# A change to a kernel

A Trainium2 kernel in Tile. Each change is traced through the code before it is run; then its result is given, and at the end why.

## The inputs

From the reference program:

~~~python
D_MODEL = 2048
BATCH = 1
SEQ = 256
DEPTH = 1
CHUNK = 64
SB_HEADS = 8
SB_HEAD_DIM = 128
SB_WIDTH = SB_HEADS * SB_HEAD_DIM
Q_BLOCK = 128
SGU_GROUPS = 8
SGU_GROUP_DIM = 128
SGU_WIDTH = SGU_GROUPS * SGU_GROUP_DIM
SGU_BLOCK = 128
N_BRANCHES = 2
IN_COLS = 3 * SB_WIDTH + 2 * SGU_WIDTH + N_BRANCHES * D_MODEL
N_GROUPS = 4
EXPERTS_PER_GROUP = 8
N_EXPERTS = N_GROUPS * EXPERTS_PER_GROUP
TOP_K_INNER = 2
D_EXPERT = 512
EXPERT_BLOCK = 128
LN_EPS = 1e-5
DEEPNORM_ALPHA = (2.0 * DEPTH) ** 0.25
DEEPNORM_BETA = (8.0 * DEPTH) ** -0.25
kernel_name = "chunk_causal_hybrid_sb_sgu_hmoe_deepnorm"
_drawn_inputs = setup_inputs
def setup_inputs(seed: int = 0) -> dict:
    key = jax.random.key(seed)
    ks = jax.random.split(key, 24)
    f32 = jnp.float32
    d = D_MODEL
    def nrm(k, shape, scale):
        return jax.random.normal(k, shape, f32) * scale
    return {
        "x": nrm(ks[0], (BATCH, SEQ, d), 1.0),
        "c": nrm(ks[1], (BATCH, d), 1.0),
        "w_ada": nrm(ks[2], (DEPTH, d, 6 * d), d ** -0.5),
        "b_ada": nrm(ks[3], (DEPTH, 6 * d), 0.01),
        "w_in": nrm(ks[4], (DEPTH, d, IN_COLS), d ** -0.5),
        "sgu_w": nrm(ks[5], (DEPTH, SGU_GROUPS, SGU_BLOCK, SGU_BLOCK), 0.5 * SGU_BLOCK ** -0.5),
        "sgu_b": 1.0 + nrm(ks[6], (DEPTH, SGU_GROUPS, SGU_BLOCK), 0.02),
        "sgu_ln_g": 1.0 + nrm(ks[7], (DEPTH, SGU_WIDTH), 0.02),
        "sgu_ln_b": nrm(ks[8], (DEPTH, SGU_WIDTH), 0.02),
        "w_proj_a": nrm(ks[9], (DEPTH, SB_WIDTH, d), SB_WIDTH ** -0.5),
        "w_proj_b": nrm(ks[10], (DEPTH, SGU_WIDTH, d), SGU_WIDTH ** -0.5),
        "w_out": nrm(ks[11], (DEPTH, d, d), DEEPNORM_BETA * d ** -0.5),
        "ln1_g": 1.0 + nrm(ks[12], (DEPTH, d), 0.02),
        "ln1_b": nrm(ks[13], (DEPTH, d), 0.02),
        "w_group": nrm(ks[14], (DEPTH, d, N_GROUPS), d ** -0.5),
        "b_group": nrm(ks[15], (DEPTH, N_GROUPS), 0.01),
        "w_router": nrm(ks[16], (DEPTH, d, N_EXPERTS), d ** -0.5),
        "b_router": nrm(ks[17], (DEPTH, N_EXPERTS), 0.01),
        "w_gate": nrm(ks[18], (DEPTH, N_EXPERTS, d, D_EXPERT), d ** -0.5),
        "w_up": nrm(ks[19], (DEPTH, N_EXPERTS, d, D_EXPERT), d ** -0.5),
        "w_down": nrm(ks[20], (DEPTH, N_EXPERTS, D_EXPERT, d), DEEPNORM_BETA * D_EXPERT ** -0.5),
        "ln2_g": 1.0 + nrm(ks[21], (DEPTH, d), 0.02),
        "ln2_b": nrm(ks[22], (DEPTH, d), 0.02),
    }
def setup_inputs(seed=0):
    import zlib
    import numpy as np
    out = dict(_drawn_inputs(seed))
    spreads = {}
    factors = {'b_ada': 4.654,
     'sgu_b': 8.0,
     'sgu_ln_g': 36.078,
     'sgu_ln_b': 36.112,
     'b_group': 64.0,
     'b_router': 19.984,
     'ln2_g': 7.489,
     'ln2_b': 7.803}
    for name, (base, spread) in spreads.items():
        noise = np.random.default_rng([zlib.crc32(name.encode()), seed]).standard_normal(out[name].shape)
        drawn = base * np.exp(spread * noise) if base else spread * noise
        out[name] = __import__('jax').numpy.asarray(drawn.astype(out[name].dtype))
    for name, factor in factors.items():
        out[name] = (out[name] * factor).astype(out[name].dtype)
    return out
~~~

## The kernel

This version passes the check below. Parts that the changes do not touch are left out, as marked.

~~~python
import math
from contextlib import ExitStack
import concourse.bass as bass
import concourse.tile as tile
from concourse import mybir
from concourse._compat import with_exitstack
F32 = mybir.dt.float32
F32R = mybir.dt.float32r
I32 = mybir.dt.int32
AF = mybir.ActivationFunctionType
ALU = mybir.AluOpType
AX = mybir.AxisListType
D = 2048
KT = 16
NT = 2
T = 256
H = 8
G = 8
NE = 32
EPS = 1e-5
ALPHA = 2.0 ** 0.25
FAR = 1000.0
NST = 4
NW = 6
NM8 = 8
NMORE = 2
ADA3 = (2, 1, 0, 0, 1, 1, 0, 1, 1, 1)
ADAM = (1, 1, 1, 1, 1, 1, 1, 1, 2, 1, 1, 1, 1, 1, 1, 1)
ADAO = (1, 1, 1, 1)
PACE0 = (2, 2, 0, 0, 0, 0, 0, 0, 0, 0)
PACE1 = (1, 1, 1, 0, 1, 1, 1, 2, 1, 0)
PACE2 = (0, 2, 2, 1, 1, 0, 1, 1, 1, 0)
# ... lines 33 to 38 stand in the diff
    nc = tc.nc
    E = mybir.EngineType
    ctx.enter_context(tc.manual_schedule(engines={E.SP, E.Pool}))
    cp = ctx.enter_context(tc.tile_pool(name="consts", bufs=1))
    wk = ctx.enter_context(tc.tile_pool(name="work", bufs=1))
    ps = ctx.enter_context(tc.tile_pool(name="psum", bufs=1, space=bass.MemoryType.PSUM))
    V, S, P, TE = nc.vector, nc.scalar, nc.gpsimd, nc.tensor
    def m8(name, dt=F32):
        return wk.tile([128, D], dt, name=name, tag="m8", bufs=NM8)
    def w8(name, dt=F32):
        return wk.tile([128, D], dt, name=name, tag="w", bufs=NW)
    def k4(name, dt=F32):
        return wk.tile([128, 1024], dt, name=name, tag="k4", bufs=1)
    def k2(name, dt=F32):
        return wk.tile([128, 512], dt, name=name, tag="k2", bufs=4)
    def k1(name, dt=F32):
        return wk.tile([128, 256], dt, name=name, tag="k1", bufs=5)
    def pa(name):
        return ps.tile([128, 512], F32, name=name, tag="pa", bufs=4)
    def pb(name):
        return ps.tile([128, 512], F32, name=name, tag="pb", bufs=4)
    def blocks(t, n=4):
        return [t[:, 512 * i:512 * (i + 1)] for i in range(n)]
    def row_bcast(v):
        return bass.AP(tensor=v.tensor, offset=v.offset, ap=[[0, 128], [1, D]])
    ring = [cp.tile([128, D], F32, name=f"ring{i}") for i in range(NST)]
    at = [0]
    def chunk(src, cond=None):
        t = ring[at[0] % len(ring)]
        at[0] += 1
        dst = t if len(src.shape) == 2 else t.rearrange("p (a b) -> p a b", a=src.shape[1])
        if cond is None:
            nc.sync.dma_start(dst, src)
        else:
            nc.sync.dma_start(dst, src, cond=cond)
        return t
    cact = cp.tile([128, KT], F32, name="cact")
    S.dma_start(cact, c_t)
    bcol = cp.tile([128, 6 * KT], F32, name="bcol")
    S.dma_start(bcol, b_adac)
    brc = cp.tile([36, 1], F32, name="brc")
    S.dma_start(brc, b_r)
    lnc = cp.tile([128, 2, G], F32, name="lnc")
    S.dma_start(lnc, sgu_ln)
    wr = cp.tile([128, KT, 36], F32, name="wr")
    S.dma_start(wr, w_r)
    l1c = cp.tile([128, 3, KT], F32, name="l1c")
    S.dma_start(l1c[:, 0:2], ln1_c)
    ones = cp.tile([128, 128], F32, name="ones")
    V.memset(ones, 1.0)
    V.memset(l1c[:, 2:3], 1.0)
    before = cp.tile([128, 128], F32, name="before")
    P.affine_select(before, ones, [[1, 128]], ALU.is_gt, 0.0, base=0, channel_multiplier=-1)
    notbefore = cp.tile([128, 128], F32, name="notbefore")
    V.tensor_scalar(notbefore, before, -1.0, 1.0, op0=ALU.mult, op1=ALU.add)
    ident = cp.tile([128, 128], F32, name="ident")
    P.affine_select(ident, ones, [[1, 128]], ALU.is_equal, 0.0, base=0, channel_multiplier=-1)
    quart = cp.tile([128, 1], F32, name="quart")
    V.memset(quart, 0.0)
    for r in range(4):
        V.memset(quart[32 * r:32 * r + 1], 1.0)
    eps = cp.tile([128, 1], F32, name="eps")
    V.memset(eps, EPS)
    desc = cp.tile([128, 8], F32, name="desc")
    P.iota(desc, pattern=[[-1, 8]], base=8, channel_multiplier=0, allow_small_or_imprecise_dtypes=True)
    slotc = cp.tile([128, 11], F32, name="slotc")
    V.memset(slotc, -1.0)
    for r in range(4):
        P.iota(slotc[32 * r:32 * r + 32, 0:1], pattern=[[0, 1]], base=0, channel_multiplier=1,
               allow_small_or_imprecise_dtypes=True)
    for h in range(2):
        P.iota(slotc[64 * h:64 * h + 64, 1 + h:9:2], pattern=[[64, 4]], base=32, channel_multiplier=1,
               allow_small_or_imprecise_dtypes=True)
        P.iota(slotc[64 * h:64 * h + 64, 9 + h:10 + h], pattern=[[0, 1]], base=0, channel_multiplier=1,
# ... lines 113 to 120 stand in the diff
    ecol = cp.tile([32, 2], F32, name="ecol")
    P.iota(ecol, pattern=[[0, 2]], base=0, channel_multiplier=1, allow_small_or_imprecise_dtypes=True)
    V.memset(erow[:, 0:1], 1e6)
    V.memset(ecol[0:1, 1:2], 1e6)
    csg = cp.tile([128, KT], F32, name="csg")
    S.activation(csg, cact, AF.Silu)
    V.tensor_scalar(bcol[:, KT:2 * KT], bcol[:, KT:2 * KT], 1.0, None, op0=ALU.add)
    V.tensor_scalar(bcol[:, 4 * KT:5 * KT], bcol[:, 4 * KT:5 * KT], 1.0, None, op0=ALU.add)
    def stats(parts, name):
        st = wk.tile([128, 4, 6], F32, name=f"st_{name}", tag="st", bufs=4)
        for i, p in enumerate(parts):
            V.bn_stats(st[:, i], p)
        return moments(st, len(parts), name)
    def moments(st, n, name):
        mv = wk.tile([128, 4], F32, name=f"mv_{name}", tag="mv", bufs=4)
        V.bn_aggr(mv[:, 0:2], st[:, :n])
# ... lines 137 to 140 left out
    def turn_x():
        X = []
        for n in range(NT):
            t = m8(f"x{n}")
            nc.sync.dma_start(t, x[n * 128:(n + 1) * 128])
            X.append(t)
        for n in range(NT):
            mv = stats(blocks(X[n]), f"x{n}")
            V.tensor_scalar(X[n], X[n], mv[:, 0:1], mv[:, 2:3], op0=ALU.subtract, op1=ALU.mult)
        for kp in range(8):
            pt = pb(f"pt{kp}")
            for k in range(2):
                for n in range(NT):
                    TE.transpose(pt[:, k * 256 + n * 128:k * 256 + (n + 1) * 128],
                                 X[n][:, (2 * kp + k) * 128:(2 * kp + k + 1) * 128], ident)
            S.copy(nT[kp // 4][:, (kp % 4) * 512:(kp % 4 + 1) * 512], pt)
    def split(w):
        wh, wl = w8("wh", F32R), w8("wl", F32R)
        S.copy(wh, w)
        V.tensor_sub(wl, w, wh)
        return wh, wl
    def split_out(dh, dl, src):
        S.copy(dh, src)
        V.tensor_sub(dl, src, dh)
    def mm3(acc, lh, ll, rh, rl, first, last):
        TE.matmul(acc, lh, rh, start=first, stop=False)
        TE.matmul(acc, lh, rl, start=False, stop=False)
        TE.matmul(acc, ll, rh, start=False, stop=last)
    big = wk.tile([128, KT * SLOTS], F32R, name="hT", tag="big", bufs=1)
    hh, hl = big[:, :2 * D], big[:, 2 * D:4 * D]
    def hT(part, kt, c0=0, c1=256):
        return part[:, kt * 256 + c0:kt * 256 + c1]
    w_at = [0]
    def in_chunk():
        i = w_at[0]
        w_at[0] += 1
        return split(chunk(w_in[i]))
    def row_part(accs, parts, kts, w, c0, first, last):
        wh, wl = parts
        for k, kt in enumerate(kts):
            s = slice(k * w + c0, k * w + c0 + 512)
# ... lines 182 to 184 left out
    def col_part(accs, parts, kts, w, c0):
        wh, wl = parts
        for t in range(4):
            for k, kt in enumerate(kts):
                s = slice(k * w + c0 + t * 128, k * w + c0 + (t + 1) * 128)
                mm3(accs[t // 2][:, (t % 2) * 256:(t % 2 + 1) * 256], wh[:, s], wl[:, s], hT(hh, kt), hT(hl, kt),
                    k == 0, kt == kts[-1])
    def col_tile(name, parts=None):
        wh, wl = parts or in_chunk()
        acc = pa(name)[:, :256]
        for kt in range(KT):
            s = slice(kt * 128, (kt + 1) * 128)
            mm3(acc, wh[:, s], wl[:, s], hT(hh, kt), hT(hl, kt), kt == 0, kt == KT - 1)
        return acc
    cols = {n: cp.tile([128, KT], F32, name=n) for n in ("sh1", "sc1", "sh2", "sc2")}
    def ada_part(v, src, k0, wd):
        pg = pb(f"pg{v}")
        comp = k2(f"comp{v}")[:, :wd]
        for i, a in enumerate(src):
            w = chunk(a)
            for k in range(D // wd):
                kt = D // wd * i + k
                col, ws = csg[:, kt:kt + 1], w[:, wd * k:wd * (k + 1)]
# ... lines 208 to 240 left out
    def in_stage(kts):
        w = D // len(kts)
        first, last = kts[0] == 0, kts[-1] == KT - 1
        for kt in kts:
# ... lines 245 to 247 left out
        for dst in (None, sut, qT, kT_, vtv):
            for g in range(2):
                c0 = g * 512 % w
# ... lines 251 to 264 left out
    gate1, gate2 = [None], [None]
# ... lines 266 to 304 left out
    def grow(extra):
        nonlocal ring
        r = at[0] % len(ring)
        ring = ring[r:] + ring[:r] + extra
        at[0] = 0
    def shrink(gone):
        nonlocal ring
        r = at[0] % len(ring)
        ring = [t for t in ring[r:] + ring[:r] if not any(t is g for g in gone)]
        at[0] = 0
# ... lines 315 to 328 left out
    nc.sync.dma_start(bsg, bass.AP(tensor=sgu_b.tensor, offset=sgu_b.offset, ap=[[0, 128], [1, 1024]]))
# ... lines 330 to 393 left out
    def head_sum(b):
        for i in range(2):
            zs, sp = tall[b][i], tall[b][2 + i]
# ... lines 397 to 419 left out
    heads.enter_context(tc.manual_schedule(engines={E.PE, E.Activation, E.DVE}))
# ... lines 421 to 441 left out
    for sg in kept:
# ... lines 443 to 446 left out
    def mT(part, kt, c0=0, c1=256):
# ... lines 448 to 458 left out
        for b, (oh, ol, sg) in enumerate(((oah, oal, sa), (obh, obl, sb))):
# ... lines 460 to 468 left out
    big = wk.tile([128, KT * SLOTS], F32, name="tl", tag="big", bufs=1)
    t_ = [big[:, n * D:(n + 1) * D] for n in range(NT)]
# ... lines 471 to 482 left out
    st1 = [wk.tile([128, 4, 6], F32, name=f"st_t{n}", tag="st", bufs=4) for n in range(NT)]
    def residual(g, n, acc):
        s = slice(g * 512, (g + 1) * 512)
        y = k2("yt")
        V.tensor_mul(y, acc, g1[:, s])
        V.scalar_tensor_tensor(t_[n][:, s], t_[n][:, s], ALPHA, y, op0=ALU.mult, op1=ALU.add)
        V.bn_stats(st1[n][:, g], t_[n][:, s])
    plT = pb("plT")[:36, :256]
    def turn(kp):
        pt = pb(f"ptr{kp}")
        for k in range(2):
            for n in range(NT):
                TE.transpose(pt[:, k * 256 + n * 128:k * 256 + (n + 1) * 128],
                             t_[n][:, (2 * kp + k) * 128:(2 * kp + k + 1) * 128], ident)
        tT = k2("tT")
        S.copy(tT, pt)
        return tT
    def route(kp, tT):
        for k in range(2):
            kt = 2 * kp + k
            TE.matmul(plT, wr[:, kt], tT[:, k * 256:(k + 1) * 256], start=kt == 0, stop=kt == KT - 1)
    c4 = cp.tile([36, 4], F32, name="c4")
    rowc = cp.tile([128, 4, 36], F32, name="rowc")
    def fold_shift():
        pr0 = pb("pr0")
        for kt in range(KT):
            TE.matmul(pr0[:36, 0:1], wr[:, kt], cols["sh2"][:, kt:kt + 1], start=kt == 0, stop=kt == KT - 1)
        V.tensor_add(c4[:, 3:4], pr0[:36, 0:1], brc)
        V.tensor_mul(wr, wr, cols["sc2"][:, :, None].to_broadcast([128, KT, 36]))
    def fold_scale():
        pr1 = pb("pr1")
        for kt in range(KT):
            TE.matmul(pr1[:36, 0:3], wr[:, kt], l1c[:, :, kt], start=kt == 0, stop=kt == KT - 1)
        V.tensor_copy(c4[:, 0:3], pr1[:36, 0:3])
        V.tensor_mul(wr, wr, l1c[:, 1, :, None].to_broadcast([128, KT, 36]))
    def fold_rows():
        prc = pb("prc")
        for i in range(4):
            TE.transpose(prc[:, i * 64:i * 64 + 36], c4[:, i:i + 1].to_broadcast([36, 128]), ident[:36, :36])
        V.tensor_copy(rowc, prc[:, :256].rearrange("p (i e) -> p i e", i=4)[:, :, :36])
    for g in range(4):
        accs = [pa(f"y{g}{n}") for n in range(NT)]
        for q in range(4):
            wh, wl = split(chunk(w_o[g * 4 + q]))
            for n in range(NT):
                for k in range(4):
                    kt = 4 * q + k
                    s = slice(k * 512, (k + 1) * 512)
                    mm3(accs[n], mT(mh, kt, n * 128, n * 128 + 128), mT(ml, kt, n * 128, n * 128 + 128),
                        wh[:, s], wl[:, s], kt == 0, kt == KT - 1)
# ... lines 533 to 542 left out
                route(kp, turn(kp))
    ctx.enter_context(tc.manual_schedule(engines={E.PE, E.Activation, E.DVE}))
    xa = [w8(f"xa{n}") for n in range(NT)]
    nh = [m8(f"nh{n}", F32R) for n in range(NT)]
    nl = [m8(f"nl{n}", F32R) for n in range(NT)]
    nst = at[0] % NST
    ring = ring[nst:] + ring[:nst]
    ring += [w8(f"ringw{i}") for i in range(4)] + [m8(f"ringm{i}") for i in range(4)]
    at[0] = 0
    def sources(e):
        return [w_gu[e, c] for c in range(8)] + [w_down[e, j * 128:(j + 1) * 128] for j in range(4)]
    def load(src, cond=None, new=()):
        t = [chunk(a, None if c in new else cond) for c, a in enumerate(src)]
        return t[:8], t[8:]
    def some(i):
        return nc.sync.value_load(cnt[:1, CS + i:CS + i + 1], min_val=0, max_val=T) > 0
# ... lines 559 to 565 stand in the diff
        c = wk.tile([128, 8], F32, name=f"sc{n}", tag=f"sc{n}")
        V.scalar_tensor_tensor(xa[n], xa[n], mv[:, 2:3], l1b, op0=ALU.mult, op1=ALU.add, accum_out=c[:, 0:1])
        V.tensor_scalar(c[:, 1:2], c[:, 0:1], -1.0 / D, None, op0=ALU.mult)
        V.scalar_tensor_tensor(c[:, 6:7], mv[:, 0:1], -1.0, mv[:, 2:3], op0=ALU.mult, op1=ALU.mult)
        sc[n] = (mv, c)
    def norm_b(n):
        c = sc[n][1]
        S.activation(nh[n], xa[n], AF.Square, bias=c[:, 1:2], accum_out=c[:, 2:3])
        S.activation(c[:, 3:4], c[:, 2:3], AF.Sqrt, bias=eps, scale=1.0 / D)
    def norm_c(n):
        mv, c = sc[n]
        V.reciprocal(c[:, 4:5], c[:, 3:4])
        V.tensor_mul(c[:, 5:6], c[:, 1:2], c[:, 4:5])
    def normed(n, dst):
        c = sc[n][1]
        S.activation(dst, xa[n], AF.Identity, bias=c[:, 5:6], scale=c[:, 4:5])
    def part(n):
        mv, c = sc[n]
        V.scalar_tensor_tensor(tmp[:, n], rowc[:, 1], c[:, 6:7], rowc[:, 0], op0=ALU.mult, op1=ALU.add)
        V.scalar_tensor_tensor(tmp[:, n], rowc[:, 2], c[:, 1:2], tmp[:, n], op0=ALU.mult, op1=ALU.add)
        V.scalar_tensor_tensor(lg[:, n], pl[:, n * 64:n * 64 + 36], mv[:, 2:3], tmp[:, n], op0=ALU.mult, op1=ALU.add)
    def rt(shape, name):
        return wk.tile([128] + shape, F32, name=name, tag=name)
    lg = rt([NT, 36], "lg")
    pp = rt([2, NT, NE], "pp")
    rw = rt([2, NT, NE], "rw")
    tmp = pp.rearrange("p a n e -> p (a n e)")[:, :NT * 36].rearrange("p (n e) -> p n e", n=NT)
# ... lines 593 to 595 left out
    mvs.append(moments(st1[1], 4, "t1"))
# ... lines 597 to 601 left out
    lT = k1("lT")
    S.copy(lT[:36], plT)
    pl = pb("pl")
    for n in range(NT):
        TE.transpose(pl[:, n * 64:n * 64 + 36], lT[:36, n * 128:(n + 1) * 128], ident[:36, :36])
    ioslot = k2("ioslot")
    P.iota(ioslot, pattern=[[1, 512]], base=0, channel_multiplier=0, allow_small_or_imprecise_dtypes=True)
    norm_b(0)
    norm_a(1, mvs[1])
    norm_b(1)
    norm_c(0)
    part(0)
    part(1)
    c = sc[0][1]
    V.tensor_scalar(t_[0], xa[0], c[:, 1:2], c[:, 4:5], op0=ALU.add, op1=ALU.mult)
    norm_c(1)
# ... lines 618 to 625 stand in the diff
    V.memset(eh[:, 2:3], 0.0)
    def first_max(vals, w, name):
        m = rt([NT, 1], name + "m")
        V.tensor_reduce(m, vals, axis=AX.X, op=ALU.max)
        oh = rt([NT, w], name + "o")
        V.tensor_tensor(oh, vals, m.to_broadcast([128, NT, w]), op=ALU.is_equal)
        V.tensor_mul(oh, oh, desc[:, None, :w].to_broadcast([128, NT, w]))
        f = rt([NT, 1], name + "f")
        V.tensor_reduce(f, oh, axis=AX.X, op=ALU.max)
        V.tensor_tensor(oh, oh, f.to_broadcast([128, NT, w]), op=ALU.is_equal)
        return m, oh
    gl = lg[:, :, 0:4]
    gm, go = first_max(gl, 4, "g")
    gob = go[:, :, :, None].to_broadcast([128, NT, 4, 8])
    el = rw[:, 0].rearrange("p n (g e) -> p n g e", g=4)
    V.tensor_mul(el, lg[:, :, 4:36].rearrange("p n (g e) -> p n g e", g=4), gob)
    ig = rt([NT, 8], "ig")
    V.tensor_reduce(ig, el.rearrange("p n g e -> p n e g"), axis=AX.X, op=ALU.add)
    m1, o1 = first_max(ig, 8, "e1")
    ig2 = rt([NT, 8], "ig2")
    V.scalar_tensor_tensor(ig2, o1, -1e30, ig, op0=ALU.mult, op1=ALU.add)
    m2, o2 = first_max(ig2, 8, "e2")
    ee = rt([2, NT, NE], "ee")
    for k, o in ((0, o1), (1, o2)):
        V.tensor_tensor(ee[:, k].rearrange("p n (g e) -> p n g e", g=4), gob,
                        o[:, :, None, :].to_broadcast([128, NT, 4, 8]), op=ALU.mult)
    V.tensor_add(eh[:, 0:2], ee[:, 0], ee[:, 1])
    pcn = pb("pcn")[:NE, :128]
    for n in range(NT):
        TE.matmul(pcn, eh[:, n], ones, start=n == 0, stop=n == NT - 1)
    cntT = k1("cntT")[:NE, :128]
    V.tensor_copy(cntT, pcn)
    pk = pb("pk")
    TE.matmul(pk[:, :96], before, eh.rearrange("p a e -> p (a e)"), start=True, stop=False, skip_group_check=True)
    TE.matmul(pk[:, 32:64], ones, eh[:, 0], start=False, stop=False, skip_group_check=True)
    TE.matmul(pk[:, :96], cntT, before[:NE, None, :NE].to_broadcast([NE, 3, NE]), start=False, stop=True,
              skip_group_check=True)
    for n in range(NT):
        TE.matmul(pk[:, 96:128], ones, eh[:, n], start=n == 0, stop=n == NT - 1, skip_group_check=True)
    ge = rt([NT, 4], "ge")
    V.tensor_tensor(ge, gl, gm.to_broadcast([128, NT, 4]), op=ALU.subtract)
    S.activation(ge, ge, AF.Exp)
    w2 = rt([NT, 1], "w2")
    V.tensor_sub(w2, m2, m1)
    S.activation(w2, w2, AF.Exp)
    for n in range(NT):
        S.activation(xa[n], xa[n], AF.Copy, scale=ALPHA)
    pos = pk[:, :64].rearrange("p (n e) -> p n e", n=NT)
    for k in range(2):
        V.tensor_mul(pp[:, k], ee[:, k], pos)
    p2 = rt([2, NT], "p2")
    V.tensor_reduce(p2, pp, axis=AX.X, op=ALU.add)
    hot = k4("hot", F32R)
    for n in range(NT):
        ht = k2("ht")
# ... lines 681 to 696 stand in the diff
    V.scalar_tensor_tensor(kc[:, 0:1], cntT[:, 0:1], float(NE), ecol[:, 1:2], op0=ALU.mult, op1=ALU.subtract)
    V.tensor_tensor(srt[:, 0], pk[:NE, 64:96], ident[:NE, :NE], op=ALU.mult)
    V.tensor_scalar(kr, kr, kc[:, 0:1], None, op0=ALU.is_gt)
    V.tensor_reduce(kc[:, 2:3], srt[:, 0], axis=AX.X, op=ALU.add)
    V.tensor_reduce(kc[:, 1:2], kr, axis=AX.X, op=ALU.add)
    for j, v in ((1, kc[:, 2:3]), (0, cntT[:, 0:1]), (2, ecol[:, 0:1])):
        V.tensor_scalar(srt[:, j], place, kc[:, 1:2], v, op0=ALU.is_equal, op1=ALU.mult)
# ... lines 704 to 712 stand in the diff
        for n in range(NT):
            TE.matmul(pg, nh[n][:, s], hot[:, n * 512:(n + 1) * 512], start=n == 0, stop=False)
            TE.matmul(pg, nl[n][:, s], hot[:, n * 512:(n + 1) * 512], start=False, stop=n == NT - 1)
        if kt % 2:
            V.tensor_scalar(xs[:, kt, :512], pg, cols["sc2"][:, kt:kt + 1], cols["sh2"][:, kt:kt + 1], op0=ALU.mult,
                            op1=ALU.add)
        else:
            S.activation(xs[:, kt, :512], pg, AF.Identity, bias=cols["sh2"][:, kt:kt + 1],
                         scale=cols["sc2"][:, kt:kt + 1])
    rwe = k2("rwe")
    rwT = k2("rwT")
    def weights():
        pg_ = rt([NT, 1], "pgrp")
        V.tensor_reduce(pg_, ge, axis=AX.X, op=ALU.add)
        V.reciprocal(pg_, pg_)
        w1 = rt([NT, 1], "w1")
        V.tensor_scalar(w1, w2, 1.0, None, op0=ALU.add)
# ... lines 730 to 732 left out
        V.tensor_mul(pp[:, 0], ee[:, 0], w1.to_broadcast([128, NT, NE]))
        V.tensor_mul(pp[:, 1], ee[:, 1], w2.to_broadcast([128, NT, NE]))
        V.tensor_add(rw[:, 1], pp[:, 0], pp[:, 1])
        far = rt([NT, NE], "far")
        V.tensor_scalar(far, eh[:, 0:2], -FAR, FAR, op0=ALU.mult, op1=ALU.add)
        V.tensor_tensor(far, far, first[:, None, :].to_broadcast([128, NT, NE]), op=ALU.subtract)
        V.tensor_tensor(rw[:, 0], pos, far, op=ALU.add)
    def weights_turned():
        prt = pb("prt")
        for a in range(2):
            for n in range(NT):
                TE.transpose(prt[:32, a * 256 + n * 128:a * 256 + (n + 1) * 128], rw[:, a, n], ident)
        V.tensor_copy(rwe[:32], prt[:32, :])
        pro = pb("pro")
        TE.matmul(pro[:32], srt[:, 3], rwe[:32], start=True, stop=True)
        V.tensor_copy(rwT[:32], pro[:32, :])
    misc, y4 = m8("misc"), m8("y4")
    g64 = misc[:, :1024].rearrange("p (b c) -> p b c", b=2)
    xnb = [misc[:, 1024 + 512 * i:1536 + 512 * i].rearrange("p (k s) -> p k s", k=KT) for i in range(2)]
    ring[8:8] = [m8(f"ringl{i}") for i in range(2)]
    at[0] = 0
    def gate2_halves():
        for b in range(2):
            for h in range(2):
                j = 2 * b + h
                for r in range(2):
                    S.copy(g64[64 * h + 32 * r:64 * h + 32 * r + 32, b], gate2[0][32 * j:32 * j + 32, :])
    P.memset(y4, 0.0)
    xw = k4("xw").rearrange("p (k s) -> p k s", k=KT)
    def slot_rows(psl, col, sl=None):
        sl = k1("sl") if sl is None else sl
# ... lines 764 to 838 stand in the diff
        if rep == 128:
            lhs = lhs.to_broadcast([32, 128])
        else:
            t = k1("selt")[:32, :128]
            V.tensor_copy(t.rearrange("p (e s) -> p e s", s=rep), lhs[:, :, None].to_broadcast([32, c1 - c0, rep]))
            lhs = t
        TE.matmul(psl, lhs, rwT[:32], start=True, stop=True)
# ... lines 846 to 910 stand in the diff
                s = xa[n][:, 512 * b:512 * (b + 1)]
# ... lines 912 to 957 stand in the diff
    V.scalar_tensor_tensor(mv[:, 1], m12[:, 0], 1.0 / D, nsh, op0=ALU.mult, op1=ALU.add)
    V.tensor_scalar(mv[:, 0], m12[:, 0], 1.0 / D, None, op0=ALU.mult)
    V.tensor_mul(mv[:, 1], mv[:, 1], mv[:, 1])
    V.scalar_tensor_tensor(mv[:, 2], m12[:, 1], 1.0 / D, mv[:, 1], op0=ALU.mult, op1=ALU.subtract)
    S.activation(mv[:, 3], mv[:, 2], AF.Sqrt, bias=eps)
    for n in range(NT):
        for b in range(4):
            t = xa[n][:, 512 * b:512 * (b + 1)]
            V.scalar_tensor_tensor(t, t, mv[:, 0, n:n + 1], l2g[b], op0=ALU.subtract, op1=ALU.mult)
            if n == 0 and b == 0:
                V.reciprocal(mv[:, 3], mv[:, 3])
            V.scalar_tensor_tensor(t, t, mv[:, 3, n:n + 1], l2b[b], op0=ALU.mult, op1=ALU.add)
            if b % 2:
                nc.sync.dma_start(out[n * 128:(n + 1) * 128, 512 * b - 512:512 * (b + 1)],
                                  xa[n][:, 512 * b - 512:512 * (b + 1)])
def _lay(i):
# ... lines 974 to 977 left out
    def turned(c0, n):
        return w[:, c0:c0 + n * 128].reshape(16, 128, n, 128).transpose(2, 1, 0, 3).reshape(n, 128, 2048)
    def rows(m, c0, n):
        return m[:, c0:c0 + n * 512].reshape(4, 4, 128, n, 512).transpose(3, 0, 2, 1, 4).reshape(n * 4, 128, 2048)
# ... lines 982 to 984 left out
    first = np.stack([rows(w, c, 1) for c in (4096, 4608, 3072, 3584, 0, 512, 1024, 1536, 2048, 2560)], 1)[1:]
# ... lines 986 to 989 left out
    gu = np.stack([a("w_gate")[0], a("w_up")[0]], 2)
    gu = gu.reshape(32, 8, 2, 128, 2, 512).transpose(0, 1, 3, 2, 4, 5).reshape(32, 8, 128, 2048)
# ... lines 992 to 996 left out
    arrays = dict(
        x=a("x")[0], c_t=a("c")[0].reshape(16, 128).T, w_ada1=wa1, w_ada2=wa2, b_ada=a("b_ada")[0],
        b_adac=a("b_ada")[0].reshape(96, 128).T, w_in=w_in,
        sgu_wt=a("sgu_w")[0].transpose(2, 0, 1), sgu_b=a("sgu_b")[0],
        sgu_ln=np.stack([a("sgu_ln_g")[0], a("sgu_ln_b")[0]]).reshape(2, 8, 128).transpose(2, 0, 1),
        w_pr=pr, w_o=rows(a("w_out")[0], 0, 4), w_r=w_r,
        b_r=np.concatenate([a("b_group")[0], a("b_router")[0]])[:, None], w_gu=gu, w_down=a("w_down")[0],
        ln1_c=np.stack([a("ln1_b")[0].reshape(16, 128), a("ln1_g")[0].reshape(16, 128)]).transpose(2, 0, 1),
        ln1_g=a("ln1_g")[0], ln1_b=a("ln1_b")[0], ln2_g=a("ln2_g")[0], ln2_b=a("ln2_b")[0])
    return {n: np.ascontiguousarray(v) for n, v in arrays.items()}
def kernel(**inputs):
# ... lines 1008 to 1011 left out
    args = [nc.dram_tensor(n, v.shape, mybir.dt.from_np(v.dtype), kind="ExternalInput").ap()
            for n, v in arrays.items()]
    args.append(nc.dram_tensor("out_0", (256, 2048), F32, kind="ExternalOutput").ap())
# ... lines 1015 to 1018 left out
~~~

## The check

Each version is built for the chip and then run in the instruction-level simulator with its race detector on. The run must end, and the outputs must be finite and agree with the reference within bounds. A version can fail by a data race, a semaphore race, a deadlock, NaN or inf, wrong values, a read of memory that it has not written, or a refusal by the build. The simulator fills memory that was never written with NaN and refuses most reads of bytes that still belong to an earlier tile. Tile gives a tile its slot at its first write; tiles of one tag take their slots in the order in which the code first writes them, while other ready work may be reordered; a deadlock over slots is found when the kernel is built.

## Change 1, to the kernel above

~~~diff
--- before.py
+++ after.py
@@ -33,6 +33,7 @@
 PACE3 = (1, 1, 2, 0, 2, 0, 1, 1, 1, 0)
 HEADA = (1,) * 8
 SLOTS = 512 + 64
+WIDE = range(2, 26, 4)
 @with_exitstack
 def trunk_kernel(ctx, tc, x, c_t, w_ada1, w_ada2, b_ada, b_adac, w_in, sgu_wt, sgu_b, sgu_ln, w_pr, w_o, w_r, b_r,
                  w_gu, w_down, ln1_c, ln1_g, ln1_b, ln2_g, ln2_b, out):
@@ -113,8 +114,9 @@
                allow_small_or_imprecise_dtypes=True)
     place = cp.tile([32, NE], F32, name="place")
     V.memset(place[:, 0:1], NE - 1.0)
-    for c0, c1, st, base in ((1, 17, 2, 8), (2, 18, 2, 0), (17, 32, 1, 16)):
-        P.iota(place[:, c0:c1:st], pattern=[[1, (c1 - c0) // st]], base=base, channel_multiplier=0,
+    for c0, c1, st, base, by in ((1, 2, 1, 6, 1), (2, 26, 4, 0, 1), (3, 27, 4, 7, 3), (4, 27, 4, 8, 3), (5, 27, 4, 9, 3),
+                                 (26, 32, 1, 25, 1)):
+        P.iota(place[:, c0:c1:st], pattern=[[by, (c1 - c0 + st - 1) // st]], base=base, channel_multiplier=0,
                allow_small_or_imprecise_dtypes=True)
     erow = cp.tile([32, NE], F32, name="erow")
     P.iota(erow, pattern=[[1, NE]], base=0, channel_multiplier=0, allow_small_or_imprecise_dtypes=True)
@@ -559,7 +561,9 @@
     def load_place(i):
         e = nc.sync.value_load(cnt[:1, ES + i:ES + i + 1], min_val=0, max_val=NE - 1)
         return load([a.rearrange("a p c -> (a p) c") for a in sources(bass.ds(e, 1))], some(i), (8, 9) if i == 1 else ())
-    first_weights = load(sources(0))
+    w0 = sources(0)
+    first_weights = load(w0[7::-1] + w0[8:])
+    first_weights = first_weights[0][::-1], first_weights[1]
     sc = [None, None]
     def norm_a(n, mv):
         V.scalar_tensor_tensor(xa[n], t_[n], mv[:, 0:1], l1g, op0=ALU.subtract, op1=ALU.mult)
@@ -618,8 +622,6 @@
     normed(0, nh[0])
     normed(1, nh[1])
     normed(1, t_[1])
-    for n in range(NT):
-        P.tensor_sub(nl[n], t_[n], nh[n])
     for n in range(NT):
         V.scalar_tensor_tensor(lg[:, n], lg[:, n], sc[n][1][:, 4:5], rowc[:, 3], op0=ALU.mult, op1=ALU.add)
     eh = rt([3, NE], "eh")
@@ -681,16 +683,10 @@
         V.tensor_scalar(ht, ioslot, p2[:, 0, n:n + 1], None, op0=ALU.is_equal)
         V.scalar_tensor_tensor(hot[:, n * 512:(n + 1) * 512], ioslot, p2[:, 1, n:n + 1], ht, op0=ALU.is_equal,
                                op1=ALU.add)
-    cnt = cp.tile([128, 5 * NE + 1], I32, name="cnt")
-    CS, FS, ES = 2 * NE + 1, 3 * NE + 1, 4 * NE + 1
-    V.tensor_copy(cnt[:, :NE], pk[:, 96:128])
-    V.tensor_copy(cnt[:, NE + 1:CS], pk[:, 64:96])
+    cnt = cp.tile([128, 5 * NE + 7], I32, name="cnt")
+    CS, FS, ES, LS, AS, VM, WS = 0, NE, 2 * NE, 3 * NE, 4 * NE, 5 * NE, 5 * NE + 1
     first = rt([NE], "first")
     V.tensor_copy(first, pk[:, 64:96])
-    mc = rt([1], "mc")
-    V.tensor_reduce(mc, pk[:, 96:128], axis=AX.X, op=ALU.max)
-    V.scalar_tensor_tensor(mc, pk[:, 96:97], 64.0, mc, op0=ALU.add, op1=ALU.max)
-    V.tensor_copy(cnt[:, NE:NE + 1], mc)
     kr, kc = bcol[:32, :NE], bcol[:32, NE:NE + 4]
     srt = notbefore[:32].rearrange("p (a e) -> p a e", a=4)
     V.scalar_tensor_tensor(kr, pk[:NE, 96:128], float(NE), erow, op0=ALU.mult, op1=ALU.subtract)
@@ -704,9 +700,23 @@
     V.tensor_scalar(srt[:, 3], place, kc[:, 1:2], None, op0=ALU.is_equal)
     psrt = pb("psrt")
     TE.matmul(psrt[:, :96], ones[:NE], srt[:, 0:3].rearrange("p a e -> p (a e)"), start=True, stop=True)
-    V.tensor_copy(cnt[:, CS:], psrt[:, :96])
-    xs = wk.tile([128, KT, SLOTS], F32, name="xs", tag="big", bufs=1)
-    P.memset(xs[:, :, 512:], 0.0)
+    V.tensor_copy(cnt[:, :3 * NE], psrt[:, :96])
+    V.tensor_scalar(cnt[:, WS:WS + 6], psrt[:, NE + 2:NE + 26:4], 32.0, 512.0, op0=ALU.add, op1=ALU.min)
+    xs = big.rearrange("p (k s) -> p k s", k=KT)
+    def low(i):
+        for n in range(NT):
+            s = slice(512 * i, 512 * (i + 1))
+            V.tensor_sub(nl[n][:, s], t_[n][:, s], nh[n][:, s])
+    def left_over():
+        lv = pp[:, 0]
+        V.tensor_scalar(lv[:, 0], cnt[:, CS:CS + NE], 32.0, None, op0=ALU.is_gt)
+        V.memset(lv[:, 0, 2:26:4], 0.0)
+        V.tensor_scalar(lv[:, 1], cnt[:, CS:CS + NE], 96.0, None, op0=ALU.is_gt)
+        V.tensor_copy(cnt[:, LS:LS + NE], lv[:, 0])
+        V.tensor_add(lv[:, 1], lv[:, 1], lv[:, 0])
+        V.tensor_copy(cnt[:, AS:AS + NE], lv[:, 1])
+        V.tensor_reduce(lv[:, 0, 0:1], lv[:, 1], axis=AX.X, op=ALU.max)
+        V.tensor_copy(cnt[:, VM:VM + 1], lv[:, 0, 0:1])
     def gather(kt):
         pg = pb("pgat")
         s = slice(kt * 128, (kt + 1) * 128)
@@ -764,75 +774,69 @@
         V.tensor_scalar(sl, psl[:, :256], slotc[:, col:col + 1], None, op0=ALU.is_equal)
         V.tensor_mul(sl, sl, psl[:, 256:])
         return sl
-    def add_rows(sl, y, done=None):
+    def add_rows(sl, y):
         for n in range(NT):
             for j in range(4):
                 po = pb("po")
                 TE.matmul(po, sl(j)[:, n * 128:(n + 1) * 128], y(j), start=True, stop=True)
                 s = xa[n][:, 512 * j:512 * (j + 1)]
                 V.tensor_add(s, s, po)
-                if done:
-                    done(n, j, s)
-    def expert(gu, dn, narrow=None, wide=None, before_c=None, own=None):
-        if wide:
-            pw = pa("pguw")
-        if narrow:
-            pn = pa("pgun")
-        for c in range(8):
-            w = gu[c].rearrange("p (k a f) -> p k a f", k=2, a=2)
+    def act(p, w, own=None):
+        sg, hb, hbT = [own[:, 256 * i:256 * (i + 1)] for i in range(3)] if own is not None else \
+            (k1("sg"), k1("hb"), k1("hbT"))
+        S.activation(sg[:, :w], p[:, :w], AF.Silu)
+        V.tensor_mul(hb[:, :w], sg[:, :w], p[:, w:2 * w])
+        pt = pa("ptr")
+        for i in range(w // 128):
+            TE.transpose(pt[:, i * 128:(i + 1) * 128], hb[:, i * 128:(i + 1) * 128], ident)
+        S.copy(hbT[:, :w], pt[:, :w])
+        return hbT
+    def gate_up(gu, c, k):
+        return gu[c].rearrange("p (k a f) -> p k a f", k=2, a=2)[:, k]
+    def narrow(gu, dn, rows, el, order=range(8), before_c=None, between=None):
+        pn = pa("pgun")
+        for i, c in enumerate(order):
             if before_c:
-                before_c(c)
+                before_c(i)
             for k in range(2):
                 kt = 2 * c + k
-                st, sp = kt == 0, kt == KT - 1
-                if narrow:
-                    for j in range(4):
-                        TE.matmul(pn[32 * j:32 * j + 32, :256].rearrange("p (a f) -> p a f", a=2), narrow[0][:, kt],
-                                  w[:, k, :, 128 * j:128 * (j + 1)], start=st, stop=sp)
-                if wide:
-                    for j in range(2):
-                        TE.matmul(pw[64 * j:64 * j + 64, :].rearrange("p (a f) -> p a f", a=2), xw[:, kt],
-                                  w[:, k, :, 256 * j:256 * (j + 1)], start=st, stop=sp)
-        def act(p, w):
-            sg, hb, hbT = [own[0][:, 256 * i:256 * (i + 1)] for i in range(3)] if own else \
-                (k1("sg"), k1("hb"), k1("hbT"))
-            S.activation(sg[:, :w], p[:, :w], AF.Silu)
-            V.tensor_mul(hb[:, :w], sg[:, :w], p[:, w:2 * w])
-            pt = pa("ptr")
-            for i in range(w // 128):
-                TE.transpose(pt[:, i * 128:(i + 1) * 128], hb[:, i * 128:(i + 1) * 128], ident)
-            S.copy(hbT[:, :w], pt[:, :w])
-            return hbT
-        if narrow:
-            hn = act(pn, 128)
-            pdn = pa("pdn")
-        if wide:
-            hw = act(pw, 256)
-            pdw = [pa(f"pdw{b}") for b in range(2)]
-        def down(j, n):
-            return dn[j][:, 512 * n:512 * (n + 1)]
+                w = gate_up(gu, c, k)
+                for j in range(4):
+                    TE.matmul(pn[32 * j:32 * j + 32, :256].rearrange("p (a f) -> p a f", a=2), rows[:, kt],
+                              w[:, :, 128 * j:128 * (j + 1)], start=i + k == 0, stop=i + k == 8)
+        hn = act(pn, 128)
+        pdn = pa("pdn")
         for j in range(4):
-            if narrow:
-                for n in range(4):
-                    TE.matmul(pdn[32 * n:32 * n + 32, :], hn[:, 32 * j:32 * j + 32], down(j, n), start=j == 0, stop=j == 3)
-            if wide:
-                l = hw[:, (j % 2) * 128 + 64 * (j // 2):(j % 2) * 128 + 64 * (j // 2) + 64]
-                for n in range(4):
-                    TE.matmul(pdw[n // 2][64 * (n % 2):64 * (n % 2) + 64, :], l, down(j, n), start=j == 0, stop=j == 3)
-        if narrow:
-            el = narrow[1]
             for n in range(4):
-                V.tensor_mul(y4[32 * el:32 * el + 32, 512 * n:512 * (n + 1)], pdn[32 * n:32 * n + 32, :],
-                             gate2[0][32 * n:32 * n + 32, :])
-        if wide:
-            ys = []
-            for b in range(2):
-                y = own[1][:, 512 * b:512 * (b + 1)] if own else k2("yw")
-                V.tensor_mul(y, pdw[b], g64[:, b])
-                ys.append(y)
-            psl = wide[0]()
-            sl = [slot_rows(psl, wide[1] + h, own and own[0][:, 1024 + 256 * h:1280 + 256 * h]) for h in range(2)]
-            add_rows(lambda j: sl[j % 2], lambda j: ys[j // 2])
+                TE.matmul(pdn[32 * n:32 * n + 32, :], hn[:, 32 * j:32 * j + 32], dn[j][:, 512 * n:512 * (n + 1)],
+                          start=j == 0, stop=j == 3)
+        if between:
+            between()
+        for n in range(4):
+            V.tensor_mul(y4[32 * el:32 * el + 32, 512 * n:512 * (n + 1)], pdn[32 * n:32 * n + 32, :],
+                         gate2[0][32 * n:32 * n + 32, :])
+    def wide(gu, dn, rows, col, own=None):
+        psl = rows()
+        sl = [slot_rows(psl, col + h, own and own[0][:, 1024 + 256 * h:1280 + 256 * h]) for h in range(2)]
+        pw = pa("pguw")
+        for kt in range(KT):
+            w = gate_up(gu, kt // 2, kt % 2)
+            for j in range(2):
+                TE.matmul(pw[64 * j:64 * j + 64, :].rearrange("p (a f) -> p a f", a=2), xw[:, kt],
+                          w[:, :, 256 * j:256 * (j + 1)], start=kt == 0, stop=kt == KT - 1)
+        hw = act(pw, 256, own and own[0])
+        pdw = [pb(f"pdw{b}") for b in range(2)]
+        for j in range(4):
+            l = hw[:, (j % 2) * 128 + 64 * (j // 2):(j % 2) * 128 + 64 * (j // 2) + 64]
+            for n in range(4):
+                TE.matmul(pdw[n // 2][64 * (n % 2):64 * (n % 2) + 64, :], l, dn[j][:, 512 * n:512 * (n + 1)],
+                          start=j == 0, stop=j == 3)
+        ys = []
+        for b in range(2):
+            y = own[1][:, 512 * b:512 * (b + 1)] if own else k2("yw")
+            V.tensor_mul(y, pdw[b], g64[:, b])
+            ys.append(y)
+        add_rows(lambda j: sl[j % 2], lambda j: ys[j // 2])
     def sel_rows(c0, c1, rep):
         psl = pb("psl")
         lhs = ident[:32, c0:c1]
@@ -846,65 +850,69 @@
         return psl
     def rows0(c):
         if c == 0:
-            gather(0)
-            gather(1)
+            low(3)
+            gather(15)
+            gather(14)
+            low(2)
+        if c in (1, 2):
+            low(2 - c)
         if c < 7:
-            gather(2 * c + 2)
-            gather(2 * c + 3)
+            gather(13 - 2 * c)
+            gather(12 - 2 * c)
         if c == 2:
             weights()
         if c == 5:
             weights_turned()
-    def leftovers(vm):
-        r, own = ring[2:], ring[:2]
-        def rest(e, t, rows, i):
-            off = 32 + 64 * i
-            f = nc.vector.value_load(cnt[:1, bass.ds(e + NE + 1, 1)], min_val=0, max_val=512 - off - 1)
-            V.tensor_copy(xw, xs[:, :, bass.ds(f + off, 64)])
-            expert(t[:8], t[8:], None, (rows, 1 + 2 * i), own=own)
-        with tc.If(vm > 96):
-            v0 = nc.values_load(cnt[:1, 0:1], min_val=0, max_val=T)
-            with tc.If(v0 > 32):
-                for t, src in zip(r, sources(0)):
-                    nc.sync.dma_start(t, src)
-                rest(0, r, lambda: sel_rows(0, 1, 128), 0)
-            with tc.For_i(0, NE, 1) as e:
-                ve = nc.values_load(cnt[:1, bass.ds(e, 1)], min_val=0, max_val=T)
-                with tc.If(ve > 96):
-                    for t, src in zip(r, sources(bass.ds(e, 1))):
-                        nc.sync.dma_start(t, src.rearrange("a p c -> (a p) c"))
-                    rc = wk.tile([128, 2, NT], F32, name="rc", tag="rc")
-                    V.tensor_copy(rc, rw[:, :, :, bass.ds(e, 1)].rearrange("p a n e -> p a (n e)"))
-                    def rows():
-                        psl = pb("pslf")
-                        for n in range(NT):
-                            for a in range(2):
-                                TE.transpose(psl[:, a * 256 + n * 128:a * 256 + (n + 1) * 128],
-                                             rc[:, a, n:n + 1].to_broadcast([128, 128]), ident)
-                        return psl
-                    rest(e, r, rows, 1)
-                    with tc.If(ve > 160):
-                        rest(e, r, rows, 2)
-                        with tc.If(ve > 224):
-                            rest(e, r, rows, 3)
-            for n in range(NT):
-                for b in range(4):
-                    s = xa[n][:, 512 * b:512 * (b + 1)]
-                    V.tensor_reduce(s12[:, 0, n, b:b + 1], s, axis=AX.X, op=ALU.add)
-                    squares(n, b, s, pb("sq"))
-    expert(*first_weights, (xs[:, :, :32], 0), before_c=rows0)
+        if c == 6:
+            left_over()
+    def leftovers():
+        r, own = ring, (y4, misc[:, 1024:])
+        with tc.For_i(0, NE, 1) as i:
+            va = nc.values_load(cnt[:1, bass.ds(i + AS, 1)], min_val=0, max_val=2)
+            with tc.If(va > 0):
+                es = nc.sync.value_load(cnt[:1, bass.ds(i + ES, 1)], min_val=0, max_val=NE - 1)
+                for t, src in zip(r, sources(bass.ds(es, 1))):
+                    nc.sync.dma_start(t, src.rearrange("a p c -> (a p) c"))
+                ev = nc.vector.value_load(cnt[:1, bass.ds(i + ES, 1)], min_val=0, max_val=NE - 1)
+                rc = wk.tile([128, 2, NT], F32, name="rc", tag="rc")
+                V.tensor_copy(rc, rw[:, :, :, bass.ds(ev, 1)].rearrange("p a n e -> p a (n e)"))
+                def rows():
+                    psl = pb("pslf")
+                    for n in range(NT):
+                        for a in range(2):
+                            TE.transpose(psl[:, a * 256 + n * 128:a * 256 + (n + 1) * 128],
+                                         rc[:, a, n:n + 1].to_broadcast([128, 128]), ident)
+                    return psl
+                def rest(j):
+                    off = 32 + 64 * j
+                    f = nc.vector.value_load(cnt[:1, bass.ds(i + FS, 1)], min_val=0, max_val=512 - off - 1)
+                    V.tensor_copy(xw, xs[:, :, bass.ds(f + off, 64)])
+                    wide(r[:8], r[8:], rows, 1 + 2 * j, own=own)
+                vl = nc.values_load(cnt[:1, bass.ds(i + LS, 1)], min_val=0, max_val=1)
+                with tc.If(vl > 0):
+                    rest(0)
+                vc = nc.values_load(cnt[:1, bass.ds(i + CS, 1)], min_val=0, max_val=T)
+                with tc.If(vc > 96):
+                    rest(1)
+                    with tc.If(vc > 160):
+                        rest(2)
+                        with tc.If(vc > 224):
+                            rest(3)
+        for n in range(NT):
+            for b in range(4):
+                s = xa[n][:, 512 * b:512 * (b + 1)]
+                V.tensor_reduce(s12[:, 0, n, b:b + 1], s, axis=AX.X, op=ALU.add)
+                squares(n, b, s, pb("sq"))
+    P.memset(xs[:, :, 512:], 0.0)
+    narrow(*first_weights, xs[:, :, :32], 0, order=range(7, -1, -1), before_c=rows0)
     gate2_halves()
-    l2r = wr.rearrange("p k e -> p (k e)")[:8, :512]
-    S.dma_start(l2r[0:4], ln2_g.rearrange("(r c) -> r c", r=4))
-    S.dma_start(l2r[4:8], ln2_b.rearrange("(r c) -> r c", r=4))
     s12 = bcol[:, 40:56].rearrange("p (a n b) -> p a n b", a=2, n=NT)
     nsh = bcol[:, 56:58]
     for n in range(NT):
         V.tensor_scalar(nsh[:, n:n + 1], sc[n][1][:, 1:2], ALPHA, None, op0=ALU.mult)
     def squares(n, b, s, to):
         S.activation(to, s, AF.Square, bias=nsh[:, n:n + 1], accum_out=s12[:, 1, n, b:b + 1])
-    def add_four(q):
-        sl = slot_rows(sel_rows(4 * q, 4 * q + 4, 32), 0)
+    def add_four(sl):
         for n in range(NT):
             for b in range(4):
                 po = pb("po")
@@ -912,46 +920,49 @@
                 TE.matmul(po, sl[:, n * 128:(n + 1) * 128], y4[:, 512 * b:512 * (b + 1)], start=True, stop=True)
                 V.scalar_tensor_tensor(s, po, 1.0, s, op0=ALU.mult, op1=ALU.add, accum_out=s12[:, 0, n, b:b + 1])
                 squares(n, b, s, po)
-    for i in range(1, NE):
-        q, el = i // 4, i % 4
+    ENG = (E.PE, E.Activation, E.DVE)
+    def at_place(i, sl=None):
         gu, dn = load_place(i)
         f = nc.gpsimd.value_load(cnt[:1, FS + i:FS + i + 1], min_val=0, max_val=512)
         P.tensor_copy(xnb[i % 2], xs[:, :, bass.ds(f, 32)])
-        narrow = (xnb[i % 2], el)
-        v = nc.values_load(cnt[:1, CS + i:CS + i + 1], engines=(E.PE, E.Activation, E.DVE), min_val=0, max_val=T)
-        if el == 0:
-            vq = v
-        def rows_from(r):
-            f = nc.vector.value_load(cnt[:1, FS + i:FS + i + 1], min_val=0, max_val=512 - r - 1)
-            V.tensor_copy(xw, xs[:, :, bass.ds(f + r, 64)])
-        def its_rows():
-            return sel_rows(i, i + 1, 128)
-        with tc.If(v > 32) as many:
-            with tc.If(v > 64) as most:
-                rows_from(32)
-                expert(gu, dn, narrow, (its_rows, 1))
-            with most.Else():
-                rows_from(0)
-                V.memset(y4[32 * el:32 * el + 32], 0.0)
-                expert(gu, dn, None, (its_rows, 9))
-        with many.Else():
-            with tc.If(v > 0):
-                expert(gu, dn, narrow)
-        if i == 3:
-            add_four(0)
-        elif el == 3:
-            with tc.If(vq > 0):
-                add_four(q)
-    vm = nc.values_load(cnt[:1, NE:NE + 1], min_val=0, max_val=T + 64)
+        if i not in WIDE:
+            narrow(gu, dn, xnb[i % 2], i % 4)
+            return
+        f = nc.gpsimd.value_load(cnt[:1, WS + i // 4:WS + i // 4 + 1], min_val=32, max_val=512)
+        P.tensor_copy(xw, xs[:, :, bass.ds(f, 64)])
+        v = nc.values_load(cnt[:1, CS + i:CS + i + 1], engines=ENG, min_val=0, max_val=T)
+        def more_rows():
+            with tc.If(v > 32):
+                wide(gu, dn, lambda: sel_rows(i, i + 1, 128), 1)
+        narrow(gu, dn, xnb[i % 2], i % 4, between=more_rows)
+    def group(q):
+        for i in range(max(1, 4 * q), 4 * q + 3):
+            at_place(i)
+        sl = slot_rows(sel_rows(4 * q, 4 * q + 4, 32), 0)
+        at_place(4 * q + 3)
+        add_four(sl)
+    l2 = []
+    def load_l2():
+        nonlocal ring
+        for v in (ln2_g, ln2_b):
+            l2.append(chunk(row_bcast(v)))
+        r = at[0] % len(ring)
+        ring = ring[r:] + ring[:r - 2]
+        at[0] = 0
+    for q in range(8):
+        if q == 7:
+            load_l2()
+        if q < 6:
+            group(q)
+            continue
+        v = nc.values_load(cnt[:1, CS + 4 * q:CS + 4 * q + 1], min_val=0, max_val=T)
+        with tc.If(v > 0, label=f"four{q}"):
+            group(q)
+    vm = nc.values_load(cnt[:1, VM:VM + 1], min_val=0, max_val=2)
     S.activation(dummy, eps, AF.Sqrt)
-    leftovers(vm)
-    def l2_rows(pool, r):
-        p = [pool("l2") for b in range(4)]
-        for b in range(4):
-            TE.matmul(p[b], ident[:8, r + b:r + b + 1].to_broadcast([8, 128]), l2r, start=True, stop=True)
-        return p
-    l2g = l2_rows(pa, 0)
-    l2b = l2_rows(pb, 4)
+    with tc.If(vm > 0, label="left"):
+        leftovers()
+    l2g, l2b = [blocks(t) for t in l2]
     m12 = bcol[:, 58:62].rearrange("p (a n) -> p a n", a=2)
     V.tensor_reduce(m12, s12, axis=AX.X, op=ALU.add)
     mv = bcol[:, 64:72].rearrange("p (a n) -> p a n", a=4)
~~~

### Trace

1. The hunks in order.
- `WIDE = range(2, 26, 4)`: places 2, 6, 10, 14, 18, 22.
- `place` iotas: new column ranges and steps.
- `first_weights`: gate/up chunks loaded 7..0 into `ring`, list reversed back.
- The Pool `tensor_sub` into `nl` is removed; `low(i)` does it on VectorE per 512 columns.
- `cnt` gets a new layout (167 columns); `mc` is removed; `xs` becomes a view of `big` (tile "tl") instead of a new tile of tag "big"; `left_over` writes LS, AS, VM.
- `expert` splits into `act`, `narrow`, `wide`; `pdw` moves from tag "pa" to "pb"; `psl` and `sl` move to the start of `wide`.
- `rows0` gathers 15..0; `leftovers` is rewritten, with `own = (y4, misc[:, 1024:])`.
- `group`, `at_place`, `load_l2`; groups 6 and 7 run under `tc.If`; `l2g`, `l2b` come from two ring tiles.

2. Is `place` a permutation? Column 0 is 31, column 1 is 6. Columns 2,6,..,22 (count 27//4=6) get 0..5. Columns 3..23 (27//4=6) get 7,10,..,22. Columns 4..24 (26//4=6) get 8,..,23. Columns 5..25 (25//4=6) get 9,..,24. Columns 26..31 get 25..30. Each of 0..31 appears once and each slice from column 2 on has 6 elements. The six fullest ranks sit at the WIDE places, and counts fall from place 24 onward, so the `v > 0` tests at places 24 and 28 cover their groups. Place 0 keeps rank 31, which is expert 0 through the 1e6 offset.

3. `cnt` layout: CS 0, FS 32, ES 64, LS 96, AS 128, VM 160, WS 161..166. `psrt[:, 34:58:4]` gives six firsts, of places 2..22, and `WS + i // 4` indexes 0..5. `min(first+32, 512) + 64 <= 576` stays inside `xs`. Every column is written before its load: `left_over` runs at c == 6 of the first `narrow`.

4. Does the aliasing of `xs` on `t_` destroy live data? `t_[0]` is `big[:, 0:2048]` and `t_[1]` is `big[:, 2048:4096]`. `gather(kt)` writes columns 576·kt to 576·kt+512. Gathers 15..8 write from 4608 upward, outside `t_`. Gather 7 writes 4032..4544 at c == 3, after `low(3)` (c 0), `low(2)` (c 0), `low(1)` (c 1) and `low(0)` (c 2). So the gathers are safe. Each gather also finds its `nl` block: kt 15..12 need block 3, kt 11 and 10 at c == 1 need block 2, kt 7 at c == 3 needs block 1.

5. The other writer of `xs` is `P.memset(xs[:, :, 512:], 0.0)`. It now stands just before `narrow(*first_weights, ...)`, and `low` is first called inside that `narrow` through `rows0`. The memset zeroes columns 576·k+512 to 576·k+576:
- k=0: 512..576; k=1: 1088..1152; k=2: 1664..1728, all in `t_[0]`;
- k=3: 2240..2304, which is `t_[1]` 192..256; k=4: `t_[1]` 768..832; k=5: 1344..1408; k=6: 1920..1984;
- k=7: 4544 upward, outside.
In program order the memset follows the writes of `t_` (`V.tensor_scalar(t_[0], ...)`, `normed(1, t_[1])`) and precedes every `V.tensor_sub(nl[n][:, s], t_[n][:, s], nh[n][:, s])`. All three use one tile, so Tile orders them write, write, read. No race and no unwritten byte follow. In the old code the subtraction came first and `xs` was a separate tile.

6. The effect of step 5. In those columns `nl = 0 - nh`. `gather` accumulates `nh·hot + nl·hot`, which gives about 0 in place of the normed value. That is 192 of 2048 features for tokens 0..127 and 256 of 2048 for tokens 128..255. After `sc2` and `sh2`, the expert input there holds only the shift. About a tenth of each gate/up contraction is lost for every token. The routing uses `lg` and is unaffected; `xa` is separate. The expert output enters through `gate2` and a `w_down` scaled by 8^-0.25, beside a residual of about ALPHA, so the output error is finite and reaches percent size on every row. This is certain on every schedule.

7. First `narrow` accumulation. `order` runs c = 7..0 with k = 0, 1. `start=i + k == 0` holds only for i=0, k=0. `stop=i + k == 8` holds only for i=7, k=1. The four j groups use separate quadrants of one bank. The Trainium skill, "PSUM — Partial Sum Buffer", states that groups in different quadrants of one bank are independent. At i=0, kt 14 and 15 are gathered; at i=7, kt 0 and 1 were gathered at c == 6. The reversed list maps `gu[c]` to source c.

8. Slots. Tag "pa" (4): `pn`, `pt`, `pdn` in `narrow`, with `pdn` live across `between()`. Inside the `If`, `pw` and `pt` are needed, while `pn` and `pt` of `narrow` are already consumed; three slots suffice. Tag "pb" (4): `psl` is consumed before the two `pdw`, which are consumed before the `po` tiles. Tag "k1" (5): for el = 2 the group's `sl` is not yet made, so `wide` holds two `sl` plus `sg`, `hb`, `hbT`, five in all. The `hn` of `narrow` is released after the `pdn` matmuls, before the block. This fits exactly. At place 4q+3, `sl` plus three tiles makes four. Tag "k2": `gate2[0]`, `rwT` and two `yw` fit in four.

9. Coverage of rows. `narrow` takes rows 0..31 and `wide` with column 1 takes rows 32..95 at WIDE places. LS flags counts above 32 elsewhere, and `rest(1..3)` takes counts above 96. In `rest`, `f + off + 64 <= 575`. The rows in `y4` for an empty place meet zero selections, and the stale weights are finite.

10. Ring. It holds 14 tiles after `ring[8:8]`. `load_l2` takes two, and `ring[r:] + ring[:r - 2]` should drop them. `at[0]` is 0 after the insertion, and places 1..27 add 27·12 = 324; with two more, 326 % 14 = 4. The slice drops indices 2 and 3, the two just loaded, and 12 tiles remain for group 7 and for `zip(r, sources)`. The two tiles `ringl` are still first written unconditionally at place 1 through `new=(8, 9)`.

11. `own` slices: `y4` columns 0..768 and 1024..1536, and `misc` columns 1024..2048, which are the finished `xnb`; `g64` is untouched. `own and own[0]` tests a tuple. Conditional DMAs nested in `tc.If` and the loop inside `If("left")` are new shapes of control flow; the Trainium skill does not say how they are built.

12. Weighing. The memset over `t_` before `low` is certain, ordered, and gives finite wrong expert inputs. A refusal or slot deadlock at build (steps 8 and 11) would come earlier but is only possible, and the printed counts fit. The forecast is a run that ends with values outside the bounds.

Verdict before the run: it gives wrong values (chance of passing: 6 in 100).

### Result

The version deadlocked.

~~~text
DeadlockException: Deadlock detected!
Tile nl1_6352 (needed by I-6540, InstTensorTensor from kernel.py::709) is waiting for a slot of tag 'm8' of pool 'work' (bufs=8); all of that tag's slots are held by nh0_6349, nh1_6350, nl0_6351, ringm0_6357, ringm1_6358, ringm2_6359, ringm3_6360, y4_6532.
If the tiles on a line above must be live at the same time, raise bufs= for their tag or give some of them another tag.
  line 1026, in kernel: with tile.TileContext(nc) as tc:
~~~

## Trying a fix

The message says nl1 waits at line 709, the subtraction in `low`, for one of 8 slots of 'm8'; nh0, nh1, nl0, ringm0 to ringm3 and y4 hold them. Change 1 removed the Pool subtraction, so `nl` is now first written inside the first `narrow`, after `P.memset(y4, 0.0)`. Thus nh (2), ringm (4), y4 and nl0 fill the tag. No holder can leave first: the gathers need nl1, and y4 and the ring are used later. A repair must first write y4 after both `nl` and before `narrow` multiplies into y4; after the last gathers, at c == 6, suits. Steps 5 and 6 hold too: the memset of `xs` zeroes `t_` before `low`, so it moves to the same place.

~~~diff
--- before.py
+++ after.py
@@ -768,5 +768,4 @@
                 for r in range(2):
                     S.copy(g64[64 * h + 32 * r:64 * h + 32 * r + 32, b], gate2[0][32 * j:32 * j + 32, :])
-    P.memset(y4, 0.0)
     xw = k4("xw").rearrange("p (k s) -> p k s", k=KT)
     def slot_rows(psl, col, sl=None):
@@ -865,4 +864,6 @@
             weights_turned()
         if c == 6:
+            P.memset(xs[:, :, 512:], 0.0)
+            P.memset(y4, 0.0)
             left_over()
     def leftovers():
@@ -904,5 +905,4 @@
                 V.tensor_reduce(s12[:, 0, n, b:b + 1], s, axis=AX.X, op=ALU.add)
                 squares(n, b, s, pb("sq"))
-    P.memset(xs[:, :, 512:], 0.0)
     narrow(*first_weights, xs[:, :, :32], 0, order=range(7, -1, -1), before_c=rows0)
     gate2_halves()
~~~

Both `nl` tiles now take slots seven and eight; after gathers 1 and 0 the four nh and nl slots go to y4, misc and the two ringl tiles. The zeroed columns follow `low(0)` at c == 2, and the first `narrow` reads only columns 0 to 31 of each slice. The remaining risk is a fault that the deadlock hid, in the nested `tc.If` blocks or the exactly filled tag k1; a pass is likelier than not. Chance of passing: 70 in 100.

The patched version passed the check.

The run confirms that the patched version builds and passes the check; it was not run on a chip. The patch cures the fault for the check and keeps the change. Of its two moves only that of `P.memset(y4, 0.0)` touches tag 'm8', since `xs` is a view of `big`. No run tested the moved `xs` memset alone, nor the wrong values of step 6. "A repair must first write y4 after both `nl`" is too narrow: the message also names raising `bufs` or another tag.

## Why change 1 failed

The rule that decides is in the check's own text: a tile gets its slot at its first write, and tiles of one tag are first written in code order. Before the change, `P.tensor_sub(nl[n], t_[n], nh[n])` stood ahead of `P.memset(y4, 0.0)`. Both `nl` tiles therefore had slots before `y4` asked for one, and the gathers could finish and free theirs.

On a chip. The build stops while the instructions are being ordered, so no program exists and nothing reaches a chip.

The trace in hindsight. Step 8 ("Slots") counted tags "pa", "pb", "k1" and "k2" and never visited "m8". Step 1 noted "The Pool `tensor_sub` into `nl` is removed; `low(i)` does it on VectorE" but did not ask where the first write of `nl[n] = m8(...)` now stood. Step 12's "the printed counts fit" therefore rested on an omitted tag.

The column arithmetic of step 5 holds on recount. No run reached the `xs` memset over `t_`, because the build stopped first. Step 6's "percent size" is unsupported by any run. Step 11 calls the loop inside `If("left")` a new shape, which is false: the old `leftovers` already had `tc.For_i(0, NE, 1)` inside `tc.If(vm > 96)`.

To carry over. When a change moves the first write of a pooled tile, list the first writes of its tag in the new code order and count the tiles still live at each of them against `bufs`. Where no slot is free, check whether any holder can be released without the waiting tile; if none can, the build deadlocks.
